# A change to a kernel

A Trainium2 kernel in Tile. Each change is traced through the code before it is run; then its result is given, and at the end why.

## The inputs

From the reference program:

~~~python
D_MODEL = 1024
BATCH = 1
SEQ = 512
DEPTH = 1
CHUNK = 128
RET_HEADS = 4
RET_DK = 128
RET_DV = 256
RET_QK_W = RET_HEADS * RET_DK
RET_V_W = RET_HEADS * RET_DV
SGU_GROUPS = 4
SGU_W = 1024
SGU_GW = SGU_W // SGU_GROUPS
D_FF = 2816
CONV_W = 3
ROPE_BASE = 10000.0
EPS = 1e-6
IN_SPLITS = (RET_QK_W, RET_QK_W, RET_V_W, RET_V_W, SGU_W, SGU_W, D_MODEL, D_MODEL)
IN_W = sum(IN_SPLITS)
kernel_name = "hybrid_retention_sgu_convffn_block"
_drawn_inputs = setup_inputs
def setup_inputs(seed: int = 0) -> dict:
    key = jax.random.key(seed)
    ks = jax.random.split(key, 20)
    f32 = jnp.float32
    nrm = lambda k, shape, s: jax.random.normal(k, shape, f32) * s
    gamma0 = 1.0 - 2.0 ** (-5.0 - np.arange(RET_HEADS, dtype=np.float32))
    logit0 = jnp.asarray(np.log(gamma0) - np.log1p(-gamma0), f32)
    return {
        "x": nrm(ks[0], (BATCH, SEQ, D_MODEL), 1.0),
        "g_pre_mix": 1.0 + nrm(ks[1], (D_MODEL,), 0.05),
        "w_in": nrm(ks[2], (D_MODEL, IN_W), D_MODEL ** -0.5),
        "ret_decay_logit": logit0[None, :] + nrm(ks[3], (2, RET_HEADS), 0.1),
        "sgu_ln_g": 1.0 + nrm(ks[4], (SGU_W,), 0.05),
        "sgu_ln_b": nrm(ks[5], (SGU_W,), 0.02),
        "w_spatial": nrm(ks[6], (SGU_GROUPS, CHUNK, CHUNK), CHUNK ** -0.5),
        "b_spatial": nrm(ks[7], (SGU_GROUPS, CHUNK), 0.02),
        "w_ret_o": nrm(ks[8], (RET_V_W, D_MODEL), RET_V_W ** -0.5),
        "w_sgu_o": nrm(ks[9], (SGU_W, D_MODEL), SGU_W ** -0.5),
        "w_out": nrm(ks[10], (D_MODEL, D_MODEL), D_MODEL ** -0.5),
        "g_post_mix": 1.0 + nrm(ks[11], (D_MODEL,), 0.05),
        "g_pre_ffn": 1.0 + nrm(ks[12], (D_MODEL,), 0.05),
        "w_up": nrm(ks[13], (D_MODEL, 2 * D_FF), D_MODEL ** -0.5),
        "conv_w": nrm(ks[14], (CONV_W, 2 * D_FF), CONV_W ** -0.5),
        "conv_b": nrm(ks[15], (2 * D_FF,), 0.02),
        "w_down": nrm(ks[16], (D_FF, D_MODEL), D_FF ** -0.5),
        "g_post_ffn": 1.0 + nrm(ks[17], (D_MODEL,), 0.05),
    }
def setup_inputs(seed=0):
    import zlib
    import numpy as np
    out = dict(_drawn_inputs(seed))
    spreads = {}
    factors = {'sgu_ln_b': 4.193, 'b_spatial': 4.633, 'conv_b': 3.396}
    for name, (base, spread) in spreads.items():
        noise = np.random.default_rng([zlib.crc32(name.encode()), seed]).standard_normal(out[name].shape)
        drawn = base * np.exp(spread * noise) if base else spread * noise
        out[name] = __import__('jax').numpy.asarray(drawn.astype(out[name].dtype))
    for name, factor in factors.items():
        out[name] = (out[name] * factor).astype(out[name].dtype)
    return out
~~~

## The kernel

This version passes the check below. Parts that the changes do not touch are left out, as marked.

~~~python
from contextlib import ExitStack, nullcontext
import numpy as np
import concourse.bass as bass
import concourse.tile as tile
from concourse import mybir
from concourse.masks import make_identity
from concourse._compat import with_exitstack
F32 = mybir.dt.float32
F32R = mybir.dt.float32r
AF = mybir.ActivationFunctionType
ALU = mybir.AluOpType
P = 128
D = 1024
S = 512
NT = S // P
KD = D // P
DFF = 2816
NF = DFF // P
H = 4
DK = 128
DV = 256
EPS = 1e-6
NW = 146
U0, GATE0, GATE1 = 32, 40, 72
LOOK = 4
NBLK = 60
WARM = 18
RES_OUT = 6
DOWN0 = NW - NF
DP = 9
WHOLE = NF - 2 * DP
EAGER = 5
WIDE = 7
ADDED = (0, 2)
UP0 = DOWN0 - 2 * NF
EARLY = 4
COUPLES = [(i, i + 1) for i in range(4, 20, 2)]
PRE, LNG, LNB = 0, 8, 16
CW, CB = 24, 24 + 3 * 2 * NF
DEC = CB + 2 * NF
NPAR = DEC + 8
@with_exitstack
def tile_block(ctx: ExitStack, tc, xT, x, wall, par, cs, wsp, bsp, gpost, gpre, gffn, out):
    nc = tc.nc
    sb = ctx.enter_context(tc.tile_pool(name="sb", bufs=1))
    pp = ctx.enter_context(tc.tile_pool(name="pp", bufs=8, space=bass.MemoryType.PSUM))
    dp_ = ctx.enter_context(tc.tile_pool(name="dp", bufs=1, space=bass.MemoryType.DRAM))
    uid = [0]
    def nm(s):
        uid[0] += 1
        return f"{s}_{uid[0]}"
    def blk(dt=F32, n="blk", shape=(P, S)):
        return sb.tile(list(shape), dt, tag="blk", bufs=NBLK, name=nm(n))
    def two(dt=F32R, n="two"):
        return sb.tile([P, 2 * S], dt, tag="two", bufs=8, name=nm(n))
    def tmp(n="tmp", shape=(P, S)):
        return sb.tile(list(shape), F32, tag="tmp", bufs=6, name=nm(n))
    def halves(n):
        return [blk(n=n), blk(n=n)]
    def small(n, w, bufs=2):
        return sb.tile([P, w], F32, tag=n, bufs=bufs, name=nm(n))
    def ps(shape=(P, S)):
        return pp.tile(list(shape), F32, tag="ps", name=nm("ps"))
    def const(n, shape):
        return sb.tile(list(shape), F32, tag=n, bufs=1, name=n)
    def copy(o, i):
        nc.scalar.activation(out=o, in_=i, func=AF.Copy)
    def as32(t):
        return t.bitcast(F32)
    def split(hi, lo, src):
        copy(hi, src)
        return nc.vector.tensor_sub(lo, src, as32(hi))
    RES1 = NW - 22 - 44
    RES0 = RES1 - RES_OUT
    FORMS = ("B11", "B21", "T1", "T2", "T3", "T4", "B22")
    units = []
    i = 0
    while i < NW:
# ... lines 79 to 82 left out
        elif GATE0 <= i < GATE1:
            units += pair[:4] + [("blk", i + 2)] + pair[4:] + [("blk", i + 3)]
            i += 4
        elif i == UP0 + 2 * COUPLES[0][0]:
            for a, b in COUPLES:
                pair = [(f, UP0 + 2 * a) for f in FORMS]
                units += pair[:4] + [("blk", UP0 + 2 * b)] + pair[4:] + [("blk", UP0 + 2 * b + 1)]
            i = UP0 + 2 * COUPLES[-1][1] + 2
        elif i == DOWN0:
            for _ in range(2):
# ... lines 93 to 97 left out
        else:
            units.append(("blk", i))
            i += 1
    w_ready, w_pos, w_held, w_raw, w_low, w_behind = {}, [0, 0], [0], {}, {}, []
    def raw_tile():
        return sb.tile([P, 1024], F32, tag="raw", bufs=4, name=nm("raw"))
    def slot(n, at=0, w=1024):
        return sb.tile([P, 1088], F32R, tag="w4", bufs=9, name=nm(n))[:, at : at + w]
    def w_block(i):
        raw = raw_tile() if i else raw0
        resident = RES0 <= i < RES1
        if i > 0:
            nc.sync.dma_start(raw, wall[i])
        if resident:
            hi, lo = [], []
            for c in range(2):
                h_, l_ = blk(F32R, "wh"), blk(F32R, "wl")
                split(h_, l_, raw[:, c * S : (c + 1) * S])
                hi.append(h_)
                lo.append(l_)
        else:
            at = 48 if i >= DOWN0 else 16 if UP0 <= i < UP0 + EARLY else 0
            hi, lo = slot("wh", at), slot("wl", at)
            if i == 0:
                pieces = [slice(0, P), slice(P, S), slice(S, 2 * S)]
                for f in pieces:
                    if f.start:
                        nc.sync.dma_start(raw[:, f], wall[i, :, f])
                    (nc.vector.tensor_copy if f.start == 0 else copy)(hi[:, f], raw[:, f])
                for f in pieces:
                    nc.vector.tensor_sub(lo[:, f], raw[:, f], as32(hi[:, f]))
            else:
                split(hi, lo, raw)
        return hi, lo
    def w_form(form, i):
        if form == "B11":
            a, b = raw_tile(), raw_tile()
            nc.sync.dma_start(a, wall[i])
            nc.sync.dma_start(b, wall[i + 1])
            w_raw["B11"], w_raw["B12"] = a[:, :S], a[:, S:]
            w_raw["B22"], w_raw["B21"] = b[:, :S], b[:, S:]
# ... lines 139 to 144 left out
        elif form == "T4":
            nc.gpsimd.tensor_tensor(out=w_raw["T4"], in0=w_raw["T2"], in1=w_raw["B21"], op=ALU.add)
        w = slot("wf", 0, 1088)
        head = form in FORMS[:4]
        at = S + 16 if (i == GATE0 if head else i == U0) or U0 < i < GATE0 else S + 48
        hi, lo = w[:, at : at + S], w[:, 16 : S + 16]
        split(hi, lo, w_raw[form])
        return hi, lo
    def w_down(form, i):
        if form == "q":
# ... lines 155 to 157 left out
        else:
            b, raw = w_raw["q"], raw_tile()
            two = "p (n c) -> p n c"
            with tc.issue_after(w_behind[0]) if w_behind and i > DOWN0 + DP + WHOLE // 2 + 1 else nullcontext():
                nc.vector.tensor_tensor(
                    out=raw[:, :512].rearrange(two, n=2), in0=b[:, :512].rearrange(two, n=2),
# ... lines 164 to 167 left out
        w = 768 if form == "q" else 1024
        hi, lo = slot("dh", 16 if i == DOWN0 else 48, w), slot("dl", 48, w)
        if w_behind:
            copy(hi, raw)
            with tc.issue_after(w_behind[0]):
                nc.vector.tensor_sub(lo, raw, as32(hi))
        else:
            w_low[form, i] = split(hi, lo, raw).ins
        return hi, lo
    def w_unit(u):
        return w_block(u[1]) if u[0] == "blk" else (w_down if u[0] in "qt" else w_form)(*u)
    def w_size(u):
        return 2 if u[0] in ("blk", "q", "t") else 1
    def w_next():
        u = units[w_pos[1]]
        w_ready[w_pos[1]] = w_unit(u)
        w_pos[1] += 1
        return w_size(u)
    def w_get(look=LOOK, most=99):
        i = w_pos[0]
        w_pos[0] += 1
        room = 2 * look + (2 if w_size(units[i]) == 2 else 0)
        n = sum(w_size(u) for u in units[i : w_pos[1]])
        while w_pos[1] < len(units) and (w_pos[1] <= i or n + w_size(units[w_pos[1]]) <= min(most, max(room, 9 if look == LOOK else 0))):
            n += w_next()
        return w_ready.pop(i)
    def mm3(o, ah, al, bh, bl, start, stop):
        nc.tensor.matmul(o, ah, bh, start=start, stop=False)
        nc.tensor.matmul(o, ah, bl, start=False, stop=False)
        nc.tensor.matmul(o, al, bh, start=False, stop=stop)
    part = const("part", [P, NPAR + 16])[:, :NPAR]
    nc.scalar.dma_start(part, par)
    raw0 = raw_tile()
    nc.scalar.dma_start(raw0[:, 0:P], wall[0, :, 0:P])
    wact = const("wact", [P, 16])
    warm = blk(n="warm", shape=(P, P))
    nc.vector.memset(warm, 0.0)
    w16 = warm.bitcast(mybir.dt.bfloat16)
    copy(wact, warm[:, 0:16])
    def col(i):
        return part[:, i : i + 1]
    xh, xl, xp2, xg = [], [], [], {}
    def load_x(k):
        t = tmp("xT")
        nc.sync.dma_start(t, xT[k])
        if k % 2 == 0:
            xp2.append((two(n="xh"), two(n="xl")))
        h_, l_ = (a[:, k % 2 * S : (k % 2 + 1) * S] for a in xp2[-1])
        nc.scalar.activation(out=h_, in_=t, func=AF.Copy, scale=col(PRE + k))
        xh.append(h_)
        xl.append(l_)
        return t
    def x_low(k, t):
        nc.vector.scalar_tensor_tensor(
            out=xl[k], in0=t, scalar=col(PRE + k), in1=as32(xh[k]), op0=ALU.mult, op1=ALU.subtract
        )
    def x_scaled(k, t):
        xg[k] = blk(n="xg")
        nc.scalar.activation(out=xg[k], in_=t, func=AF.Copy, scale=col(PRE + k))
    hold = raw_tile()
    nc.vector.memset(hold[:, 0:16], 0.0)
    qk = [ps() for _ in range(8)]
    for _ in range(WARM):
        nc.tensor.matmul(qk[7][:, 0 : 2 * P], w16[:, 0:P], w16, start=True, stop=True)
    xts = []
    for k in range(KD):
        xt = load_x(k)
        xts.append(xt)
        if k:
            x_low(k, xt)
        if k == 2:
            copy(hold[:, 0:16], as32(xl[1])[:, 0:16])
        wh, wl = w_get(1 if k < 4 else LOOK)
        if k == 0:
            x_low(k, xt)
            for half in range(2):
                for a, b in ((wh, xh), (wl, xh), (wh, xl)):
                    for m in range(4 * half, 4 * half + 4):
                        nc.tensor.matmul(
                            qk[m], a[:, m * P : (m + 1) * P], b[0], start=a is wh and b is xh, stop=False
                        )
            continue
        if k > 1 and (k - 2) % 4 < 2:
            x_scaled(k - 2, xts[k - 2])
        for m in range(8):
            c = slice(m * P, (m + 1) * P)
            mm3(qk[m], wh[:, c], wl[:, c], xh[k], xl[k], False, k == KD - 1)
    T0, T1 = slice(0, 256), slice(256, 512)
    forms = {n: [] for n in ("S1", "S2", "S3", "S4")}
    def x_forms(k, a=None, b=None, forms=forms):
        a, b = a or xg[k], b or xg[k + 4]
        s_ = blk(n="xs")
        nc.vector.tensor_sub(s_[:, T0], a[:, T1], b[:, T1])
        nc.vector.tensor_sub(s_[:, T1], s_[:, T0], a[:, T0])
        nc.vector.tensor_sub(a[:, T0], a[:, T0], a[:, T1])
        nc.vector.tensor_add(a[:, T1], b[:, T0], s_[:, T1])
        for names, s_ in (("S1", "S2"), s_), (("S3", "S4"), a):
            h_, l_ = blk(F32R, "sh"), blk(F32R, "sl")
            split(h_, l_, s_)
            for n, t in zip(names, (T0, T1)):
                forms[n].append((h_[:, t], l_[:, t]))
    ident = const("ident", [P, P])
    make_identity(nc, ident)
    ones = const("ones", [P, P])
    nc.gpsimd.memset(ones, 1.0)
    wst = blk(n="wst")
    nhalf = const("nhalf", [P, 16])
    nc.gpsimd.memset(nhalf, -0.5)
    def rsqrt(o, v, scale, w):
        t = small("rs", 16, 4)
        nc.gpsimd.tensor_scalar(
            out=t[:, :w], in0=v, scalar1=scale, scalar2=EPS, op0=ALU.mult, op1=ALU.add
        )
        nc.gpsimd.tensor_tensor(out=o, in0=t[:, :w], in1=nhalf[:, :w], op=ALU.pow)
    ss = const("ss", [P, 16])
    for t in range(NT):
        for n in range(2):
            xt = blk(n="x0")
            nc.sync.dma_start(xt, x[t, :, n * S : (n + 1) * S])
            nc.scalar.activation(
                out=xt, in_=xt, func=AF.Square, accum_out=ss[:, 4 * n + t : 4 * n + t + 1]
            )
    nc.vector.tensor_add(ss[:, :NT], ss[:, :NT], ss[:, NT : 2 * NT])
    rstd = const("rstd", [P, NT])
    rsqrt(rstd, ss[:, :NT], 1.0 / D, NT)
    for k in range(2):
        x_forms(k)
    lgt = part[:, DEC : DEC + 8]
    la, lb, lc, lg = (const(n, [P, 8]) for n in ("la", "lb", "lc", "lg"))
    v = nc.vector
    v.tensor_scalar(out=la, in0=lgt, scalar1=-1.0, scalar2=None, op0=ALU.mult)
    v.tensor_tensor(out=la, in0=la, in1=lgt, op=ALU.min)
    nc.scalar.activation(out=la, in_=la, func=AF.Exp)
    v.tensor_scalar(out=lb, in0=la, scalar1=2.0, scalar2=None, op0=ALU.add)
    v.reciprocal(out=lb, in_=lb)
    v.tensor_mul(la, la, lb)
    v.tensor_mul(lb, la, la)
    v.tensor_scalar(out=lc, in0=lb, scalar1=1.0 / 21, scalar2=None, op0=ALU.mult)
    for c in range(19, 1, -2):
        v.scalar_tensor_tensor(
            out=lc, in0=lc, scalar=1.0 / c, in1=lb, op0=ALU.add, op1=ALU.mult
        )
    v.scalar_tensor_tensor(out=lc, in0=lc, scalar=1.0, in1=la, op0=ALU.add, op1=ALU.mult)
    v.tensor_scalar(out=lg, in0=lgt, scalar1=0.0, scalar2=None, op0=ALU.min)
    v.scalar_tensor_tensor(
        out=lg, in0=lc, scalar=-2.0, in1=lg, op0=ALU.mult, op1=ALU.add
    )
    v.tensor_scalar(out=lg[:, 4:8], in0=lg[:, 4:8], scalar1=-1.0, scalar2=None, op0=ALU.mult)
    raw = []
    for m in range(8):
        t = blk(n="qkraw")
        if m % 2:
            nc.vector.tensor_copy(t, qk[m])
        else:
            copy(t, qk[m])
        raw.append(t)
    rb = ps()
    for t in range(NT):
        nc.tensor.matmul(
            rb[:, t * P : (t + 1) * P],
            rstd[:, t : t + 1].to_broadcast([P, P]),
            ident,
            start=True,
            stop=True,
        )
    rbc = blk(n="rbc")
# ... lines 334 to 340 left out
    def iota(o, pattern, base, mult):
        nc.gpsimd.iota(
            o, pattern=pattern, base=base, channel_multiplier=mult,
            allow_small_or_imprecise_dtypes=True,
        )
    (dp, dn), (xp, xn) = halves("dd"), halves("xx")
    def clip(o, i, op):
        v.tensor_scalar(out=o, in0=i, scalar1=0.0, scalar2=None, op0=op)
    iota(dp.rearrange("p (i n) -> p i n", i=2), [[-P, 2], [1, 256]], 0, -1)
    clip(dn, dp, ALU.min)
    clip(dp, dp, ALU.max)
    iota(xp, [[1, S]], -255, 0)
    iota(xn, [[1, S]], -256, 0)
    clip(xp, xp, ALU.max)
    clip(xn, xn, ALU.min)
    ze = const("ze", [P, NT])
    iota(ze[:, 0:2], [[-P, 2]], 255, -1)
    iota(ze[:, 2:4], [[-P, 2]], 0, -1)
    zt = const("zt", [P, H, NT])
    for h in range(H):
        v.tensor_scalar(out=zt[:, h, 0:2], in0=ze[:, 0:2], scalar1=lg[:, h : h + 1], scalar2=None, op0=ALU.mult)
        v.tensor_scalar(out=zt[:, h, 2:4], in0=ze[:, 2:4], scalar1=lg[:, 4 + h : 5 + h], scalar2=None, op0=ALU.mult)
    nc.scalar.activation(out=zt, in_=zt, func=AF.Exp)
    v.tensor_scalar(out=zt, in0=zt, scalar1=DK ** -0.5, scalar2=None, op0=ALU.mult)
    def powers(o, p, n, h):
        v.tensor_scalar(out=o, in0=p, scalar1=lg[:, h : h + 1], scalar2=None, op0=ALU.mult)
        v.scalar_tensor_tensor(
            out=o, in0=n, scalar=lg[:, 4 + h : 5 + h], in1=o, op0=ALU.mult, op1=ALU.add
        )
        nc.scalar.activation(out=o, in_=o, func=AF.Exp)
        return o
    def rotary(m):
        a, b = blk(n="rot"), tmp("rb")
        v.tensor_mul(a, raw[m], cosr)
        v.tensor_mul(b[0:64], raw[m][64:128], sinr[64:128])
        v.tensor_mul(b[64:128], raw[m][0:64], sinr[0:64])
        v.tensor_add(a, a, b)
        return a
    def parts(src, n):
        h_, l_ = blk(F32R, n), blk(F32R, n)
        split(h_, l_, src)
        return h_, l_
    hd = {}
    def prep(h):
        k = rotary(4 + h)
        kp = parts(k, "k")
        q = rotary(h)
        qp = parts(q, "q")
        xi = powers(tmp("xi"), xp, xn, h)
        v.tensor_mul(q, q, xi)
        hd[h] = [qp, kp, parts(q, "qx"), k]
    def k_rows(h):
        k = hd[h][3]
        p = ps()
        for t in range(NT):
            nc.tensor.transpose(p[:, t * P : (t + 1) * P], k[:, t * P : (t + 1) * P], ident)
        kt = tmp("kt")
        v.tensor_mul(
            kt.rearrange("p (t d) -> p t d", t=NT),
            p.rearrange("p (t d) -> p t d", t=NT),
            zt[:, h, :, None].to_broadcast([P, NT, P]),
        )
        hd[h][3] = parts(kt, "kz")
    def t_group():
        acc = [ps() for _ in range(NT)]
        for kp in range(4):
            wh, wl = w_get()
            for t in range(NT):
                c = slice(t * P, (t + 1) * P)
                for kk in range(2):
                    k = 2 * kp + kk
                    f = slice(kk * S, (kk + 1) * S)
                    nc.tensor.matmul(acc[t], xh[k][:, c], wh[:, f], start=k == 0, stop=False)
                    nc.tensor.matmul(acc[t], xh[k][:, c], wl[:, f], start=False, stop=False)
                    nc.tensor.matmul(acc[t], xl[k][:, c], wh[:, f], start=False, stop=k == KD - 1)
            yield acc
    vh, vl = {}, {}
    def v_evac(acc, nh):
        for t in range(NT):
            h_, l_ = blk(F32R, "vh"), blk(F32R, "vl")
            nc.scalar.activation(out=h_, in_=acc[t], func=AF.Copy, scale=rstd[:, t : t + 1])
            v.scalar_tensor_tensor(
                out=l_, in0=acc[t], scalar=rstd[:, t : t + 1], in1=as32(h_),
                op0=ALU.mult, op1=ALU.subtract,
            )
            vh[t, nh], vl[t, nh] = h_, l_
# ... lines 427 to 430 left out
    o_sb = {}
    mv = const("mv", [P, NT, H, 2])
    orstd = const("orstd", [P, H, NT])
    def scores(h):
        (qh, ql), (kh, kl) = hd[h][:2]
        dec = powers(tmp("dec"), dp, dn, h)
        sm = []
        for c in range(2):
            s = ps()
            n = slice(c * 256, (c + 1) * 256)
            for i in range(2):
                m = slice((2 * c + i) * P, (2 * c + i + 1) * P)
                mm3(s[:, i * 256 : (i + 1) * 256], kh[:, m], kl[:, m], qh[:, n], ql[:, n], True, True)
            m = tmp("sm")
            v.scalar_tensor_tensor(
                out=m, in0=s, scalar=DK ** -0.5, in1=dec, op0=ALU.mult, op1=ALU.mult
            )
            sm.append(parts(m, "sm"))
        return sm
    def states(h):
        nh, e = h // 2, slice((h % 2) * DV, (h % 2 + 1) * DV)
        kh, kl = hd[h][3]
        s = ps()
        for d in range(2):
            for i in range(2):
                t = 2 * d + i
                c = slice(t * P, (t + 1) * P)
                mm3(s[:, d * DV : (d + 1) * DV], kh[:, c], kl[:, c], vh[t, nh][:, e], vl[t, nh][:, e],
                    i == 0, i == 1)
        return parts(s, "st")
    def values(h, sm, st):
        nh, e = h // 2, slice((h % 2) * DV, (h % 2 + 1) * DV)
        xh_, xl_ = hd[h][2]
        for n2 in range(2):
            o = ps()
            for nn in range(2):
                n = 2 * n2 + nn
                oo = o[:, nn * DV : (nn + 1) * DV]
                for i in range(2):
                    c = slice(i * 256 + nn * P, i * 256 + (nn + 1) * P)
                    t = 2 * n2 + i
                    mm3(oo, sm[n2][0][:, c], sm[n2][1][:, c], vh[t, nh][:, e], vl[t, nh][:, e],
                        i == 0, False)
                c = slice(n * P, (n + 1) * P)
                d = slice((1 - n2) * DV, (2 - n2) * DV)
                mm3(oo, xh_[:, c], xl_[:, c], st[0][:, d], st[1][:, d], False, True)
            for nn in range(2):
                n = 2 * n2 + nn
# ... lines 479 to 492 left out
    svz = {}
    sst = const("sst", [P, NT, 2, 6])
    smv = const("smv", [P, NT, 2])
    srstd = const("srstd", [P, NT])
    def sv_evac(acc, nh):
        for t in range(NT):
            z = blk(n="sv")
            nc.scalar.activation(
                out=z, in_=acc[t], func=AF.Gelu_apprx_tanh, scale=rstd[:, t : t + 1]
            )
            v.bn_stats(out=sst[:, t, nh, :], in_=z)
            svz[t, nh] = z
        if nh == 1:
            for t in range(NT):
                v.bn_aggr(out=smv[:, t, :], in_=sst[:, t].rearrange("p a b -> p (a b)"))
            rsqrt(srstd, smv[:, :, 1], 1.0, NT)
    def sv_norm():
        for t in range(NT):
            for q in range(2):
                z = svz[t, q]
                v.tensor_scalar(
                    out=z, in0=z, scalar1=smv[:, t, 0:1], scalar2=srstd[:, t : t + 1],
                    op0=ALU.subtract, op1=ALU.mult,
                )
    ogh, ogl = [], []
    def transposed(src, hi, lo):
        for f in range(4):
            p = ps()
            for t in range(NT):
                nc.tensor.transpose(p[:, t * P : (t + 1) * P], src[t][:, f * P : (f + 1) * P], ident)
            h_, l_ = blk(F32R, "gh"), blk(F32R, "gl")
            split(h_, l_, p)
            hi.append(h_)
            lo.append(l_)
    def g_evac(acc, nh):
        for t in range(NT):
            g = tmp("g")
            nc.scalar.activation(out=g, in_=acc[t], func=AF.Silu, scale=rstd[:, t : t + 1])
            v.tensor_mul(o_sb[t, nh], o_sb[t, nh], g)
    def g_turn(nh):
        transposed([o_sb[t, nh] for t in range(NT)], ogh, ogl)
    for h in range(H):
        gen = t_group()
        k_rows(h)
        sm = scores(h)
        acc = next(gen)
        st = states(h)
        next(gen)
        if h + 1 < H:
            prep(h + 1)
        values(h, sm, st)
        for _ in gen:
            pass
        (v_evac, sv_evac, sv_evac, g_evac)[h](acc, (1, 0, 1, 0)[h])
    for n, acc in enumerate(t_group()):
        if n == 0:
            g_turn(0)
        if n < 2:
            for k in (n + 2, n + 6):
                t = tmp("xT")
                nc.gpsimd.dma_start(t, xT[k])
                x_scaled(k, t)
            x_forms(n + 2)
    sv_norm()
    g_evac(acc, 1)
    def f_block(ah, al, n, between=None):
        wh, wl = w_get()
        o = ps()
        for k in range(n):
            if between and k == n // 2:
                between()
            c = slice(k * P, (k + 1) * P)
            mm3(o, wh[:, c], wl[:, c], ah[k], al[k], k == 0, k == n - 1)
        return o
    def x_act(k, t):
        return xh[k][:, t], xl[k][:, t]
    class Pair:
        def __init__(self, func, alloc, act=x_act, forms=forms, scale=None):
            self.func, self.t, self.scale = func, [alloc(), alloc()], scale
            self.act, self.forms = act, forms
            self.b = [ps() for _ in range(3)]
        def product(self, b, act, first, w=None):
            wh, wl = w or w_get()
            o = self.b[b][:, T0]
            for k in range(4):
                c = slice(k * P, (k + 1) * P)
                h_, l_ = act(k)
                for n, (w_, a_) in enumerate(((wh, h_), (wh, l_), (wl, h_))):
                    nc.tensor.matmul(
                        o, w_[:, c], a_, start=first and k == n == 0, stop=k == 3 and n == 2,
                        skip_group_check=True,
                    )
            return o
        def x(self, first, t):
            return lambda k: self.act(first + k, t)
        def s(self, n):
            return lambda k: self.forms[n][k]
        def part1(self):
            c0, c1 = self.t
            o = self.product(0, self.x(0, T0), True)
            copy(c0[:, T0], o)
            o = self.product(1, self.x(4, T0), True)
            v.tensor_add(c0[:, T0], o, c0[:, T0])
            self.product(2, self.s("S1"), True)
            o = self.product(0, self.s("S2"), False)
            copy(c1[:, T0], o)
            if self.scale is not None:
                v.tensor_mul(c0[:, T0], c0[:, T0], self.scale[:, T0])
        def part2(self):
            c0, c1 = self.t
            o = self.product(0, self.s("S3"), False)
            copy(c1[:, T1], o)
            v.tensor_sub(c1[:, T1], self.b[2][:, T0], c1[:, T1])
            self.w = w_get(), w_get()
        def part3(self):
            c0, c1 = self.t
            o = self.product(0, self.x(4, T1), False, self.w[0])
            if self.scale is None:
                copy(c0[:, T1], o)
            else:
                v.tensor_mul(c0[:, T1], o, self.scale[:, T1])
                nc.scalar.activation(out=c0, in_=c0, func=self.func)
            o = self.product(2, self.s("S4"), False, self.w[1])
            v.tensor_sub(c1[:, T0], o, c1[:, T0])
            if self.scale is not None:
                v.tensor_mul(c1, c1, self.scale)
                nc.scalar.activation(out=c1, in_=c1, func=self.func)
    nc.sync.dma_start(wst, wsp)
    bst = blk(n="bst")
    nc.gpsimd.dma_start(bst, bsp.rearrange("g p -> (g p)")[None, :].to_broadcast([P, S]))
    rws = blk(n="rws")
    def row_sums():
        rw = ps()
        nc.tensor.matmul(rw, ones, wst, start=True, stop=True)
        copy(rws, rw)
    uT, late = [], None
    for j in range(KD // 2):
        p = Pair(AF.Gelu_apprx_tanh, lambda: blk(n="u"), scale=rbc)
        p.part1()
        if late:
            late.part3()
        else:
            g_turn(1)
            row_sums()
        p.part2()
        late = p
        uT += p.t
    yh, yl = [], []
    def mix(j):
        gs = slice((j // 2) * P, (j // 2 + 1) * P)
        add = tmp("add", (P, P))
        v.scalar_tensor_tensor(
            out=add, in0=rws[:, gs], scalar=col(LNB + j), in1=bst[:, gs],
            op0=ALU.mult, op1=ALU.add,
        )
        o = ps()
        for t in range(NT):
            nc.tensor.matmul(
                o[:, t * P : (t + 1) * P],
                svz[t, j // 4][:, (j % 4) * P : (j % 4 + 1) * P],
                wst[:, gs],
                start=True,
                stop=True,
            )
        m = tmp("mix")
        v.scalar_tensor_tensor(
            out=m.rearrange("p (t q) -> p t q", t=NT),
            in0=o.rearrange("p (t q) -> p t q", t=NT),
            scalar=col(LNG + j),
            in1=add[:, None, :].to_broadcast([P, NT, P]),
            op0=ALU.mult,
            op1=ALU.add,
        )
        v.tensor_mul(uT[j], m, uT[j])
        h_, l_ = blk(F32R, "yh"), blk(F32R, "yl")
        split(h_, l_, uT[j])
        yh.append(h_)
        yl.append(l_)
    def gated_pair(ah, al, late=None):
        p = Pair(AF.Sigmoid, lambda: tmp("sig"), scale=rbc)
        p.part1()
        if late:
            late.part3()
        o = [f_block(ah, al, KD)]
        p.part2()
        o.append(f_block(ah, al, KD, p.part3))
        return zip(o, p.t)
    r = []
    for j in range(KD // 2):
        for o, t in gated_pair(ogh, ogl, late if j == 0 else None):
            b = blk(n="r")
            v.tensor_mul(b, o, t)
            r.append(b)
        mix(2 * j)
        mix(2 * j + 1)
    mh, ml = [], []
    for j in range(KD // 2):
        for i, (o, t) in enumerate(gated_pair(yh, yl)):
            v.tensor_mul(t, o, t)
            nc.gpsimd.tensor_tensor(out=t, in0=t, in1=r[2 * j + i], op=ALU.add)
            h_, l_ = blk(F32R, "mh"), blk(F32R, "ml")
            split(h_, l_, t)
            mh.append(h_)
            ml.append(l_)
    def bcast(src, n):
        t = halves(n)
        for i in range(2):
            nc.gpsimd.dma_start(t[i], src[None, i * S : (i + 1) * S].to_broadcast([P, S]))
        return t
    class Down:
        def __init__(self, ah, al, nk, res):
            self.a, self.nk, self.res = (ah, al), nk, res
            self.acc = [[ps(), ps()] for _ in range(NT)]
            for k in range(nk - res):
                wh, wl = w_get()
                for t in range(NT):
                    for n in range(2):
                        f = slice(n * S, (n + 1) * S)
                        self.mms(t, k, n, wh[:, f], wl[:, f])
            self.held = [w_get() for _ in range(res)]
        def mms(self, t, k, n, bh, bl):
            c = slice(t * P, (t + 1) * P)
            ah, al = self.a[0][k][:, c], self.a[1][k][:, c]
            o = self.acc[t][n]
            nc.tensor.matmul(o, ah, bh, start=k == 0, stop=False)
            nc.tensor.matmul(o, ah, bl, start=False, stop=False)
            nc.tensor.matmul(o, al, bh, start=False, stop=k == self.nk - 1)
        def finish(self, t, n):
            for i, (wh, wl) in enumerate(self.held):
                self.mms(t, self.nk - self.res + i, n, wh[n], wl[n])
            return self.acc[t][n]
    def mean_square(q, i, p):
        j = tmp("junk")[:, : p.shape[-1]]
        nc.scalar.activation(out=j, in_=p, func=AF.Square, scale=D ** -0.5, accum_out=q[:, i : i + 1])
    def row_scale(q):
        s_, o = small("qs", 1, 4), small("qr", 1, 4)
        i = v.scalar_tensor_tensor(
            out=s_, in0=q[:, 0:1], scalar=EPS, in1=q[:, 1:2], op0=ALU.add, op1=ALU.add
        )
        nc.gpsimd.tensor_tensor(out=o, in0=s_, in1=nhalf[:, 0:1], op=ALU.pow)
        return o, i
    gpm, gpf = bcast(gpost, "gpm"), bcast(gpre, "gpr")
    h2h, h2l = ([two(n=n).rearrange("p (i s) -> p i s", i=2) for _ in range(4)] for n in ("h2h", "h2l"))
    h2r = [[blk(n="h2r") for _ in range(4)] for _ in range(2)]
    x1 = [[dp_.tile([P, S], F32, tag=f"x1_{t}{n}", name=f"x1_{t}{n}") for n in range(2)] for t in range(NT)]
    def norms(t, acc):
        xt = halves("x1")
        for n in range(2):
            nc.sync.dma_start(xt[n], x[t, :, n * S : (n + 1) * S])
        q = small("q", 2, 4)
        for n in range(2):
            mean_square(q, n, acc[n])
        sc, _ = row_scale(q)
        q = small("q", 2, 4)
        for n in range(2):
            z = tmp("z")
            v.scalar_tensor_tensor(
                out=z, in0=acc[n], scalar=sc, in1=gpm[n], op0=ALU.mult, op1=ALU.mult
            )
            v.tensor_add(xt[n], xt[n], z)
            mean_square(q, n, xt[n])
            nc.gpsimd.dma_start(x1[t][n], xt[n])
            if n == 0 and t in ADDED:
                nc.gpsimd.dma_start(out[t, :, 0:S], xt[0])
        return xt, q
    def scaled(xt, q):
        sc, _ = row_scale(q)
        zs = []
        for n in range(2):
            z = tmp("xn")
            v.scalar_tensor_tensor(
                out=z, in0=xt[n], scalar=sc, in1=gpf[n], op0=ALU.mult, op1=ALU.mult
            )
            zs.append(z)
        return zs
    def turn(t, zs):
        g, c = t // 2, slice((t % 2) * P, (t % 2 + 1) * P)
        raws = []
        for n in range(2):
            p = ps()
            for f in range(4):
                nc.tensor.transpose(p[:, f * P : (f + 1) * P], zs[n][:, f * P : (f + 1) * P], ident)
            for i in range(2):
                hi, lo = (h[2 * n + i][:, :, t * P : (t + 1) * P] for h in (h2h, h2l))
                raw = h2r[g][2 * n + i].rearrange("p (i n) -> p i n", i=2)[:, :, c]
                pf = p[:, 2 * i * P : 2 * (i + 1) * P].rearrange("p (i n) -> p i n", i=2)
                copy(hi, pf)
                low = v.tensor_sub(lo, pf, as32(hi))
                raws.append((raw, pf))
        for raw, pf in raws:
            copy(raw, pf)
        return low
    def h2(k, t):
        return tuple(h[k // 2][:, k % 2, t] for h in (h2h, h2l))
    h2forms = {n: [None] * 4 for n in ("S1", "S2", "S3", "S4")}
    def h2_parts(n, i, src):
        h_, l_ = blk(F32R, "sh"), blk(F32R, "sl")
        split(h_, l_, src)
        for j in range(2):
            f = slice(j * 256, (j + 1) * 256)
            h2forms[n][2 * i + j] = h_[:, f], l_[:, f]
    def h2_sums(i):
        a0, b0, a1, b1 = h2r[0][i], h2r[0][i + 2], h2r[1][i], h2r[1][i + 2]
        v.tensor_sub(b1, a1, b1)
        v.tensor_sub(a1, a0, a1)
        v.tensor_sub(a0, b1, a0)
        v.tensor_add(b0, b0, a0)
        for n, t in zip(("S1", "S2", "S3", "S4"), (b1, a0, a1, b0)):
            h2_parts(n, i, t)
    def h2_block(w, o, q, between=None):
        wh, wl = w
        for k in range(KD):
            if between and k == KD // 2:
                between()
            c = slice(k * P, (k + 1) * P)
            mm3(o[:, q], wh[:, c], wl[:, c], *h2(k, q), k == 0, k == KD - 1)
    def up_block(between=None):
        (wh, wl), o = w_get(), ps()
        for k in range(KD):
            if between and k == KD // 2:
                between()
            c = slice(k * P, (k + 1) * P)
            mm3(o, wh[:, c], wl[:, c], *h2(k, slice(0, S)), k == 0, k == KD - 1)
        return o
    early_w, early_o = [], []
    def early(e, q, between=None):
        if q == 0:
            early_w.append(w_get(1))
            early_o.append(ps())
        h2_block(early_w[e], early_o[e], (T0, T1)[q], between)
    dn_ = Down(mh, ml, KD, RES_OUT)
    zs = {}
    for t in range(NT):
        acc = [dn_.finish(t, 0)]
        if t > 1:
            low = turn(t - 2, zs[t - 2])
        if t == 3:
            with tc.issue_after(low.ins):
                zs[2] = scaled(*xq)
        acc.append(dn_.finish(t, 1))
        xq = norms(t, acc)
        if t != 2:
# ... lines 835 to 839 left out
    for e in range(EARLY):
        early(e, 1)
    gp, dforms = [], []
    def conv(o, m):
        c = tmp("cv")
        nc.scalar.activation(
            out=c, in_=o, func=AF.Identity, scale=col(CW + 3 * m + 1), bias=col(CB + m)
        )
        v.scalar_tensor_tensor(
            out=c[:, 1:S], in0=o[:, 0 : S - 1], scalar=col(CW + 3 * m), in1=c[:, 1:S],
            op0=ALU.mult, op1=ALU.add,
        )
        v.scalar_tensor_tensor(
            out=c[:, 0 : S - 1], in0=o[:, 1:S], scalar=col(CW + 3 * m + 2), in1=c[:, 0 : S - 1],
            op0=ALU.mult, op1=ALU.add,
        )
        return c
    def gated(ca, cb):
        nc.scalar.activation(out=ca, in_=ca, func=AF.Gelu_apprx_tanh)
        gp.append(blk(n="gp"))
        v.tensor_mul(gp[-1], ca, cb)
    def two_parts(t, wide=False):
        if wide:
            w = two(n="fw")
            h_, l_ = w[:, :S], w[:, S:]
        else:
            h_, l_ = blk(F32R, "fh"), blk(F32R, "fl")
        split(h_, l_, t)
        return h_, l_
    def down_forms(j):
        a, b = gp[2 * j], gp[2 * j + 1]
        first = blk(F32R, "fa")
        split(first[:, T0], first[:, T1], a[:, T0])
        s_ = blk(n="fs")
        v.tensor_sub(s_[:, T0], a[:, T1], b[:, T1])
        v.tensor_sub(s_[:, T1], s_[:, T0], a[:, T0])
        v.tensor_sub(a[:, T0], a[:, T0], a[:, T1])
        v.tensor_add(a[:, T1], b[:, T0], s_[:, T1])
        bh, bl = two_parts(b, j >= WIDE)
        sh, sl = two_parts(s_, j >= WIDE)
        th, tl = two_parts(a, j >= WIDE)
        dforms.append({
            "A11": (first[:, T0], first[:, T1]), "A12": (bh[:, T0], bl[:, T0]), "A22": (bh[:, T1], bl[:, T1]),
            "S1": (sh[:, T0], sl[:, T0]), "S2": (sh[:, T1], sl[:, T1]),
            "S3": (th[:, T0], tl[:, T0]), "S4": (th[:, T1], tl[:, T1]),
        })
    def tile_done(i, o):
        gated(*(conv(t, 2 * i + s_) for s_, t in enumerate(o)))
        if i < COUPLES[-1][1]:
            if i in (7, 11, 13, 17):
                down_forms(len(dforms))
        elif len(dforms) < EAGER:
            down_forms(len(dforms))
    couples = dict(COUPLES)
    i = 0
    while i < NF:
        if i in couples:
# ... lines 897 to 899 left out
            p.part2()
            o.append(up_block(p.part3))
            tile_done(i, p.t)
            tile_done(i + 1, o)
            i += 2
        else:
            o = []
            for e in (2 * i, 2 * i + 1):
                o.append(early_o[e] if e < EARLY else up_block())
            if i < 2:
                h2_sums(i)
# ... lines 911 to 913 left out
    UNITS = (("q", 0, "A11"), ("q", 2, "A12"), ("q", 1, "S4"), ("t", 0, "S1"), ("t", 2, "S2"), ("t", 1, "S3"), ("t", 3, "A22"))
    M1, M2, M3, M5, M6, M7, M4, M8 = range(8)
    whole = []
    def products(m, j, steps={}, one=False):
        for n, (unit, at, act) in enumerate(UNITS):
            if n in (0, 3):
                wh, wl = w_get(most=9 if one and j == DP - 1 else 99)
            if j == 0 and n not in m:
                m[n] = ps()
            f = slice(at * 256, (at + 1) * 256)
            ah, al = dforms[j][act]
            for t in range(2):
                c = slice(t * P, (t + 1) * P)
                o = m[n][:, t * 256 : (t + 1) * 256]
                for i, (a_, w_) in enumerate(((ah, wh), (ah, wl), (al, wh))):
                    nc.tensor.matmul(
                        o, a_[:, c], w_[:, f], start=j == t == i == 0,
                        stop=j == DP - 1 and i == 2 and n not in (M2, M3, M4), skip_group_check=True,
                    )
            steps.get(n, lambda: None)()
    def add_whole(m, t, g, w, last=False, banks=(0, 1)):
        wh, wl = w
        c = slice(t * P, (t + 1) * P)
        for n in banks:
            b = ((M2, M3), (M4, M8))[t // 2][n]
            o = m[b][:, (t % 2) * 256 : (t % 2 + 1) * 256]
            for k in range(2):
                f = slice(k * S + n * 256, k * S + (n + 1) * 256)
                ah, al = whole[2 * g + k]
                for i, (a_, w_) in enumerate(((ah, wh), (ah, wl), (al, wh))):
                    nc.tensor.matmul(
                        o, a_[:, c], w_[:, f], start=b == M8 and t == 2 and g == k == i == 0,
                        stop=last and k == 1 and i == 2, skip_group_check=True,
                    )
    m = {}
# ... lines 949 to 952 left out
    def after7():
        v.tensor_add(e1, m[M7], uu)
        v.tensor_sub(yy, m[M5], e1)
        w_behind.append(v.tensor_sub(c12, m[M5], uu).ins)
    def after4(yy=yy):
        v.tensor_add(c21, m1[M4], e0)
        v.tensor_add(c12, c12, e3)
        v.tensor_add(c22, c22, yy)
# ... lines 961 to 966 left out
    for j in range(DP):
        products(m, j, steps if j == DP - 1 else {}, True)
        if j + 1 < DP:
            with tc.issue_after(w_low["t", DOWN0 + j + 1]):
                for kind, i in {0: later[:1], 1: later[1:3], 2: later[3:4], 3: later[4:6], 4: later[6:7], 5: later[7:]}.get(j, ()):
                    if kind == "w":
                        whole.append(two_parts(gp[2 * DP + i], i > 1))
                    else:
                        down_forms(i)
# ... lines 976 to 984 left out
    def first_share(t):
        zg.append(blk(n="zg"))
        for i in range(2):
            src = c4[2 * (t // 2) + i][:, (t % 2) * 256 : (t % 2 + 1) * 256]
            j = tmp("junk")
            nc.scalar.activation(out=j[:, :256], in_=src, func=AF.Square, scale=D ** -0.5, accum_out=qn[t][:, 2 + i : 3 + i])
            v.tensor_mul(zg[t][:, i * 256 : (i + 1) * 256], src, gpf[0][:, i * 256 : (i + 1) * 256])
        v.tensor_add(qn[t][:, 0:1], qn[t][:, 2:3], qn[t][:, 3:4])
# ... lines 993 to 995 left out
    def after6():
        v.tensor_add(uu, m[M6], e1)
        v.tensor_sub(xx, m[M5], uu)
    def after7():
        v.tensor_add(uu, m[M7], uu)
        v.tensor_sub(yy, m[M5], uu)
# ... lines 1002 to 1011 left out
    PIECES = [whole_rows, ((0, 256), (256, 512), (512, 1024)), whole_rows, ((0, 512), (512, 768), (768, 1024))]
    def rows(t, sc, z, xt, some=(0, 1, 2)):
        last = t == NT - 1
        for i, (a, b) in enumerate(PIECES[t]):
            if i not in some or a == 0 and t in ADDED:
                continue
            f = slice(a % S, a % S + b - a)
            o = z[a // S][:, f]
            v.scalar_tensor_tensor(
                out=o, in0=o, scalar=sc, in1=xt[a // S][:, f], op0=ALU.mult, op1=ALU.add
            )
            (nc.scalar if last and i == 1 else nc.sync).dma_start(out[t, :, a:b], o)
# ... lines 1024 to 1033 left out
    for t in (0, 2, 1, 3):
        last = t == NT - 1
        xt = xs[t]
# ... lines 1037 to 1062 left out
        with tc.issue_after(qs.ins):
            if wait:
                rows(*wait, (1, 2) if last else (0, 1))
        wait = (t, sc, (zg[t], zs_), xt)
    rows(*wait)
def _parts(a, n, w):
    k = a.shape[0] // P
    return a.reshape(k, P, n, w).transpose(2, 1, 0, 3).reshape(n, P, k * w)
def _rows(a):
    return a.reshape(a.shape[0] // P, P, a.shape[1])
def _pairs(a):
    return a.reshape(4, 2, P, S).transpose(0, 2, 1, 3).reshape(4, P, 2 * S)
def _inter(a, b):
    return np.stack([a, b], 1).reshape(2 * a.shape[0], *a.shape[1:])
def _two(a):
    b = _parts(a, 8, P).reshape(4, 2, P, 2, S)
    return np.stack([
        np.concatenate([b[:, 0, :, 0], b[:, 1, :, 0]], -1), np.concatenate([b[:, 1, :, 1], b[:, 0, :, 1]], -1),
    ], 1)
def _up(a):
    for i, _ in COUPLES:
        b, c = a[2 * i].reshape(P, 2, S), a[2 * i + 1].reshape(P, 2, S)
        a[2 * i : 2 * i + 2] = np.stack([
            np.concatenate([b[:, 0], c[:, 0]], -1), np.concatenate([c[:, 1], b[:, 1]], -1),
        ])
    return a
def _gates(a, w):
    return np.concatenate([_two(a), _parts(w, 8, P).reshape(4, 2, P, 1024)], 1).reshape(16, P, 1024)
def _quads(a):
    b = a.reshape(DP, 2, P, 2, 256)
    return np.concatenate([b[:, 0, :, 0], b[:, 1, :, 1], b[:, 1, :, 0], b[:, 0, :, 1]], -1)
def _down(a):
    r = 2 * DP * P
    return np.concatenate([
        p for n in range(2) for c in [a[:, n * S : (n + 1) * S]]
        for p in (_quads(c[:r]), c[r:].reshape(WHOLE // 2, 2, P, S).transpose(0, 2, 1, 3).reshape(-1, P, 1024))
    ])
def _cols(a):
    return np.ascontiguousarray(a.reshape(-1, P).T)
def _rope():
    half = DK // 2
    inv = (1.0 / (np.float32(10000.0) ** (np.arange(half, dtype=np.float32) / np.float32(half)))).astype(np.float32)
    ang = (np.arange(S, dtype=np.float32)[None, :] * inv[:, None]).astype(np.float32).astype(np.float64)
    c, s = np.cos(ang), np.sin(ang)
    return np.stack([np.concatenate([c, c]), np.concatenate([s, -s])]).astype(np.float32)
def kernel(**inputs):
# ... lines 1109 to 1130 left out
    par = np.concatenate([
        _cols(i["g_pre_mix"]), _cols(i["sgu_ln_g"]), _cols(i["sgu_ln_b"]), cw, cb,
        np.broadcast_to(i["ret_decay_logit"].reshape(1, 8), (P, 8)),
    ], 1)
# ... lines 1135 to 1148 left out
    args = [
        nc.dram_tensor(n, a.shape, mybir.dt.from_np(a.dtype), kind="ExternalInput").ap()
        for n, a in arrays.items()
    ]
    o = nc.dram_tensor("out", (NT, P, D), F32, kind="ExternalOutput").ap()
# ... lines 1154 to 1158 left out
~~~

## The check

Each version is built for the chip and then run in the instruction-level simulator with its race detector on. The run must end, and the outputs must be finite and agree with the reference within bounds. A version can fail by a data race, a semaphore race, a deadlock, NaN or inf, wrong values, a read of memory that it has not written, or a refusal by the build. The simulator fills memory that was never written with NaN and refuses most reads of bytes that still belong to an earlier tile. Tile gives a tile its slot at its first write; tiles of one tag take their slots in the order in which the code first writes them, while other ready work may be reordered; a deadlock over slots is found when the kernel is built. The race detector takes semaphore waits and drains, with what follows from them, as order. Queue order serves between TensorE's matmuls and transposes, except in the row-tile case below; on another engine it does not order a compute instruction's write after an earlier compute instruction's read, whatever the distance. It also counts as data races, when nothing orders them, two engines on one PSUM bank and 32-partition quadrant, reads included; two matmuls from different row tiles of one tiling mode into one bank and quadrant; and two Pool instructions in which different Q7 cores both read or both write the same 16 partitions, the cores being counted from each operand's start partition. A wait on an engine's compute instruction covers its earlier compute instructions. Most reads of SBUF or PSUM bytes last written under another tensor's name are refused, padding included.

## Change 1, to the kernel above

~~~diff
--- before.py
+++ after.py
@@ -23,7 +23,8 @@
 NW = 146
 U0, GATE0, GATE1 = 32, 40, 72
 LOOK = 4
-NBLK = 60
+NBLK = 48
+NODD = 6
 WARM = 18
 RES_OUT = 6
 DOWN0 = NW - NF
@@ -51,6 +52,8 @@
         return f"{s}_{uid[0]}"
     def blk(dt=F32, n="blk", shape=(P, S)):
         return sb.tile(list(shape), dt, tag="blk", bufs=NBLK, name=nm(n))
+    def odd(low, dt=F32, n="odd", shape=(P, S)):
+        return sb.tile(list(shape), dt, tag="odd" + "hl"[low], bufs=NODD, name=nm(n))
     def two(dt=F32R, n="two"):
         return sb.tile([P, 2 * S], dt, tag="two", bufs=8, name=nm(n))
     def tmp(n="tmp", shape=(P, S)):
@@ -199,8 +202,10 @@
     nc.scalar.dma_start(part, par)
     raw0 = raw_tile()
     nc.scalar.dma_start(raw0[:, 0:P], wall[0, :, 0:P])
-    wact = const("wact", [P, 16])
-    warm = blk(n="warm", shape=(P, P))
+    warm = odd(False, n="warm", shape=(P, P))
+    wact, nhalf = const("wact", [P, 16]), const("nhalf", [P, 16])
+    odd(True, n="none")
+    ss, zt, la, lb = const("ss", [P, 16]), const("zt", [P, H, NT]), const("la", [P, 8]), const("lb", [P, 8])
     nc.vector.memset(warm, 0.0)
     w16 = warm.bitcast(mybir.dt.bfloat16)
     copy(wact, warm[:, 0:16])
@@ -271,7 +276,6 @@
     ones = const("ones", [P, P])
     nc.gpsimd.memset(ones, 1.0)
     wst = blk(n="wst")
-    nhalf = const("nhalf", [P, 16])
     nc.gpsimd.memset(nhalf, -0.5)
     def rsqrt(o, v, scale, w):
         t = small("rs", 16, 4)
@@ -279,10 +283,9 @@
             out=t[:, :w], in0=v, scalar1=scale, scalar2=EPS, op0=ALU.mult, op1=ALU.add
         )
         nc.gpsimd.tensor_tensor(out=o, in0=t[:, :w], in1=nhalf[:, :w], op=ALU.pow)
-    ss = const("ss", [P, 16])
     for t in range(NT):
         for n in range(2):
-            xt = blk(n="x0")
+            xt = odd(n, n="x0")
             nc.sync.dma_start(xt, x[t, :, n * S : (n + 1) * S])
             nc.scalar.activation(
                 out=xt, in_=xt, func=AF.Square, accum_out=ss[:, 4 * n + t : 4 * n + t + 1]
@@ -293,7 +296,7 @@
     for k in range(2):
         x_forms(k)
     lgt = part[:, DEC : DEC + 8]
-    la, lb, lc, lg = (const(n, [P, 8]) for n in ("la", "lb", "lc", "lg"))
+    lc, lg = const("lc", [P, 8]), const("lg", [P, 8])
     v = nc.vector
     v.tensor_scalar(out=la, in0=lgt, scalar1=-1.0, scalar2=None, op0=ALU.mult)
     v.tensor_tensor(out=la, in0=la, in1=lgt, op=ALU.min)
@@ -356,7 +359,6 @@
     ze = const("ze", [P, NT])
     iota(ze[:, 0:2], [[-P, 2]], 255, -1)
     iota(ze[:, 2:4], [[-P, 2]], 0, -1)
-    zt = const("zt", [P, H, NT])
     for h in range(H):
         v.tensor_scalar(out=zt[:, h, 0:2], in0=ze[:, 0:2], scalar1=lg[:, h : h + 1], scalar2=None, op0=ALU.mult)
         v.tensor_scalar(out=zt[:, h, 2:4], in0=ze[:, 2:4], scalar1=lg[:, 4 + h : 5 + h], scalar2=None, op0=ALU.mult)
@@ -377,7 +379,8 @@
         v.tensor_add(a, a, b)
         return a
     def parts(src, n):
-        h_, l_ = blk(F32R, n), blk(F32R, n)
+        still = n in ("k", "kz", "sm", "qx")
+        h_, l_ = (odd(low, F32R, n) if still else blk(F32R, n) for low in (False, True))
         split(h_, l_, src)
         return h_, l_
     hd = {}
@@ -533,8 +536,8 @@
         transposed([o_sb[t, nh] for t in range(NT)], ogh, ogl)
     for h in range(H):
         gen = t_group()
+        sm = scores(h)
         k_rows(h)
-        sm = scores(h)
         acc = next(gen)
         st = states(h)
         next(gen)
@@ -618,9 +621,9 @@
                 v.tensor_mul(c1, c1, self.scale)
                 nc.scalar.activation(out=c1, in_=c1, func=self.func)
     nc.sync.dma_start(wst, wsp)
-    bst = blk(n="bst")
+    bst = odd(False, n="bst")
     nc.gpsimd.dma_start(bst, bsp.rearrange("g p -> (g p)")[None, :].to_broadcast([P, S]))
-    rws = blk(n="rws")
+    rws = odd(True, n="rws")
     def row_sums():
         rw = ps()
         nc.tensor.matmul(rw, ones, wst, start=True, stop=True)
@@ -680,7 +683,7 @@
     r = []
     for j in range(KD // 2):
         for o, t in gated_pair(ogh, ogl, late if j == 0 else None):
-            b = blk(n="r")
+            b = odd(len(r) % 2, n="r")
             v.tensor_mul(b, o, t)
             r.append(b)
         mix(2 * j)
@@ -733,7 +736,7 @@
         return o, i
     gpm, gpf = bcast(gpost, "gpm"), bcast(gpre, "gpr")
     h2h, h2l = ([two(n=n).rearrange("p (i s) -> p i s", i=2) for _ in range(4)] for n in ("h2h", "h2l"))
-    h2r = [[blk(n="h2r") for _ in range(4)] for _ in range(2)]
+    h2r = [[odd(k, n="h2r") for _ in range(4)] for k in range(2)]
     x1 = [[dp_.tile([P, S], F32, tag=f"x1_{t}{n}", name=f"x1_{t}{n}") for n in range(2)] for t in range(NT)]
     def norms(t, acc):
         xt = halves("x1")
@@ -856,7 +859,8 @@
         return c
     def gated(ca, cb):
         nc.scalar.activation(out=ca, in_=ca, func=AF.Gelu_apprx_tanh)
-        gp.append(blk(n="gp"))
+        late = len(gp) >= 2 * EAGER and len(gp) < 2 * EAGER + 2 * NODD
+        gp.append(odd(len(gp) % 2, n="gp") if late else blk(n="gp"))
         v.tensor_mul(gp[-1], ca, cb)
     def two_parts(t, wide=False):
         if wide:
~~~

### Trace

**Step 1, the hunks in order.**
- Constants: tag `blk` goes from 60 slots to 48, and `NODD = 6` is new.
- `odd(low, ...)`: tags `oddh` and `oddl`, 6 slots each, [128, 512] in 4-byte types.
- `warm` moves to `oddh`. An `oddl` tile "none" is created and never written. `nhalf`, `ss`, `zt`, `la`, `lb` are only declared earlier.
- `x0` moves to the odd tags, 4 tiles each.
- `parts`: names k, kz, sm, qx move to the odd tags; q and st stay in `blk`.
- The head loop calls `scores(h)` before `k_rows(h)`.
- `bst` goes to `oddh` and `rws` to `oddl`. `r` alternates, 4 each. `h2r[0]` is in `oddh`, `h2r[1]` in `oddl`.
- `gated`: gp 10..21 go to the odd tags; gp 0..9 stay in `blk`.

**Step 2, space and early declarations.** A slot is 512 x 4 = 2048 bytes per partition. Twelve leave `blk` and twelve appear under odd, so the total is unchanged. `nhalf` is still written by `nc.gpsimd.memset(nhalf, -0.5)` before `rsqrt` reads it. `ss` gets its bytes from `accum_out`, and `zt`, `la`, `lb` keep their first writes. "none" is never written, so it takes no slot. `"hl"[low]` receives only 0, 1, False or True. The memset, copy, DMA and tensor operands keep their engines and memory.

**Step 3, odd tags in the heads.** Per head and tag the order is now k, qx (from `prep`), sm, sm (`scores`), kz (`k_rows`). Is there a cycle at `prep(1)`? Head 0 holds k0, qx0, sm0, sm1, kz0, which is 5. k1 takes the sixth slot. qx1 waits for k0, whose last reader is `scores(0)`, already earlier in the code. `values(0)` then frees sm0, sm1 and qx0 before head 1's sm tiles. The middle and last heads repeat this; head 3 has no following `prep`. No cycle there.

**Step 4, the swap.** `scores` reads `hd[h][:2]`. `k_rows` reads entry 3 and replaces it, and `states` reads the replacement afterwards. `t_group()` is a generator, so its banks are still taken at `next(gen)`. `scores` takes two banks and `k_rows` one, and values are unaffected.

**Step 5, odd tags later.** `bst` plus four r gives 5 in `oddh`; `rws` plus four r gives 5 in `oddl`. h2r is written in `turn` (partly left out), 4 per tag, after the second gate loop has read r. `h2_sums` runs at i = 0 and 1, before gp 10. Then gp 10, 12, ..., 20 fill `oddh` and gp 11, ..., 21 fill `oddl`: six each, an exact fit, with nothing in these tags afterwards.

**Step 6, `blk` around the gates.** At the last `gl` of `g_turn(1)` the live tiles are: forms 4 x 4 = 16, gh/gl 16, svz 8, rbc, wst, and u 2, which makes 44; the o_sb tiles (if they are `blk`; their allocation is left out) have had their last reads by then. Then u 0..5 bring the count to 16 + 16 + 8 + 2 + 6 = 48, and u 6 asks for a 49th. Is that a closed cycle? The svz tiles for nh = 0 are freed by the matmuls of `mix(0)`..`mix(3)`. Those need neither u 6 nor a new `blk` tile, and r is now in the odd tags. The pending u pair holds three banks and leaves five, which a gate pair (three) and its two `f_block` outputs fill. Reordered ready work can therefore free slots here. This place alone proves nothing, so the search continues where tiles have to live together.

**Step 7, `blk` in the down projection.** Count one `down_forms(j)` from its printed lines. `first = blk(F32R, "fa")` is one. `two_parts(b, ...)`, `two_parts(s_, ...)`, `two_parts(a, ...)` are six more while `j >= WIDE` is false. With `WIDE = 7`, entries j = 0..6 keep 7 `blk` tiles each in `dforms`, and j = 7 and 8 keep one each, their other parts being in tag `two`. `fs` is temporary.
- After j = 0: 7.
- After j = 4 (`EAGER = 5`): 35.
- After j = 5: 42.
- After j = 6: 49.

The tag has 48 slots. The first two `whole` entries, with `i > 1` false, need four more, and j = 7 and 8 two more: 55 in total. Before the change 60 slots held these; the slots given to gp 10..21 now bear other tags and cannot serve them.

**Step 8, can an early entry be released in time?** Entry 0 is read by `products(m, 0)`. Is it read again? `_down` lays out weights with `for n in range(2)` over the two column halves, the units at `DOWN0` are queued `for _ in range(2)`, and `m1[M4]` appears in `after4`. Both column halves multiply the same activations, so a second run of `products` reads every `dforms[j]`. Its call sits in left-out lines, but the two halves and `m1` leave that as its role.

Could that second run's j = 0 be moved ahead of `down_forms(6)`? `m[n] = ps()` takes seven banks for the first run, each accumulating from j = 0 to j = DP - 1 = 8. `pp` has 8 buffers. The second run's j = 0 needs seven accumulators of its own, and at most one bank is free. Banks are released only after the first run's final products at j = 8, which need `dforms[6]`, `dforms[7]` and `dforms[8]`.

**Step 9, the circle.** The last tile of `down_forms(6)` (at the latest) waits for a `blk` slot. All 48 hold parts of entries 0..6. These wait for the second run's reads, the second run waits for PSUM banks, the banks wait for `products(m, 6)`, and that waits for the missing tile. Other `blk` tiles alive then, such as `fs` or the source a (gp 12, in odd), do not loosen this; any extra `blk` tile moves the stop earlier. Reordering cannot open it, since every edge is a data or slot dependency.

**Step 10, remaining places.** The late `gp` tiles are written by `v.tensor_mul(gp[-1], ca, cb)` before any read, under their own names. No matmul, bank or semaphore is added by hand, so no race or stale read appears from the printed lines.

**Step 11, weighing.** The odd tags fit everywhere, space is unchanged, and the gate phase is tight but has a way out. The down phase needs 49 coexisting `blk` tiles from `dforms` 0..6 alone against `NBLK = 48`, on every schedule. The forecast is a slot deadlock found when the kernel is built.

Verdict before the run: it deadlocks (chance of passing: 4 in 100).

### Result

The version deadlocked.

~~~text
DeadlockException: Deadlock detected!
Tile fh_1275_7525 (needed by I-7527, InstActivation from kernel.py::70) is waiting for a slot of tag 'blk' of pool 'sb' (bufs=48); all of that tag's slots are held by fa_1050_6187, fa_1087_6417, fa_1153_6857, fa_1190_7078, fa_1252_7384, fa_1273_7517, fa_984_5747, fh_1052_6195, fh_1054_6199, fh_1056_6203, fh_1089_6425, fh_1091_6429, fh_1093_6433, fh_1155_6865, fh_1157_6869, fh_1159_6873, fh_1192_7086, fh_1194_7090, fh_1196_7094, fh_1242_7320, fh_1250_7380, fh_1254_7392, fh_1256_7396, fh_1258_7400, fh_986_5755, fh_988_5759, fh_990_5763, fl_1053_6196, fl_1055_6200, fl_1057_6204, fl_1090_6426, fl_ [cut]
Tile dl_1312_7800 (needed by I-7802, InstTensorTensor from kernel.py::75) is waiting for a slot of tag 'w4' of pool 'sb' (bufs=9); all of that tag's slots are held by dh_1289_7622, dh_1297_7671, dh_1300_7695, dh_1308_7744, dh_1311_7799, dl_1290_7623, dl_1298_7672, dl_1301_7696, dl_1309_7745.
Tile raw_1322_7930 (needed by I-7931, InstDMACopy from kernel.py::159) is waiting for a slot of tag 'raw' of pool 'sb' (bufs=4); all of that tag's slots are held by raw_1310_7797, raw_1313_7821, raw_1316_7853, raw_1319_7877.
If the tiles on a line above must be live at the same time, raise bufs= for their tag or give some of them another tag.
  line 1158, in kernel: with tile.TileContext(nc) as tc:
~~~

## Trying a fix

Steps 7 to 9 found this: fh_1275_7525 is the hi part after fa_1273_7517, the seventh fa, likely down_forms(6). The 48 blk slots hold form parts; the list is cut. Short-lived gp 10..21 took the twelve odd slots; twelve lasting form parts should.

~~~diff
--- before.py
+++ after.py
@@ -860,13 +860,12 @@
     def gated(ca, cb):
         nc.scalar.activation(out=ca, in_=ca, func=AF.Gelu_apprx_tanh)
-        late = len(gp) >= 2 * EAGER and len(gp) < 2 * EAGER + 2 * NODD
-        gp.append(odd(len(gp) % 2, n="gp") if late else blk(n="gp"))
+        gp.append(blk(n="gp"))
         v.tensor_mul(gp[-1], ca, cb)
-    def two_parts(t, wide=False):
+    def two_parts(t, wide=False, apart=False):
         if wide:
             w = two(n="fw")
             h_, l_ = w[:, :S], w[:, S:]
         else:
-            h_, l_ = blk(F32R, "fh"), blk(F32R, "fl")
+            h_, l_ = (odd(low, F32R, n) if apart else blk(F32R, n) for low, n in ((False, "fh"), (True, "fl")))
         split(h_, l_, t)
         return h_, l_
@@ -880,7 +879,7 @@
         v.tensor_sub(a[:, T0], a[:, T0], a[:, T1])
         v.tensor_add(a[:, T1], b[:, T0], s_[:, T1])
-        bh, bl = two_parts(b, j >= WIDE)
-        sh, sl = two_parts(s_, j >= WIDE)
-        th, tl = two_parts(a, j >= WIDE)
+        bh, bl = two_parts(b, j >= WIDE, j in (2, 3))
+        sh, sl = two_parts(s_, j >= WIDE, j in (2, 3))
+        th, tl = two_parts(a, j >= WIDE, j in (2, 3))
         dforms.append({
             "A11": (first[:, T0], first[:, T1]), "A12": (bh[:, T0], bl[:, T0]), "A22": (bh[:, T1], bl[:, T1]),
~~~

Entries 2 and 3 put six parts in each odd tag, after h2r is read. The lasting blk demand falls from 55 to 43, and down_forms(6) peaks at exactly 48 with gp 12..17, 20 and 21, just as the kernel before peaked at 60. Space is unchanged. The left-out tail may want blk slots that now free later, and races in the heads have not yet been tested; both weigh less than the exact count. Chance of passing: 77 in 100.

The patched version passed the check.

The pass confirms that 43 lasting `blk` parts fit and that the tail finds its slots. The patch cures the fault and adds no order; it gives up only the odd slots for gp 10..21. It was not run on a chip. "The 48 blk slots hold form parts" is inexact: one is likely `fs`, four likely `whole` parts. The exact peak of 48 and the 60 before rest on left-out order and were not measured. The tiles named do not give 48 together: entries 0 to 6 keep 37 `blk` parts, the first two `whole` entries 4, and the eight gp tiles make 49. The count comes to 48 only because gp 13 is read for the last time before entry 6's last two parts are written; it is lower still if the left-out order turns gp 20 into its `whole` part first, as the numbers in the tile names suggest.

## Why change 1 failed

The rule, stated in the message, is that a tile waits for a slot of its own tag: a free slot in `oddh` or `oddl` cannot serve `blk`. Before the change, `NBLK = 60` and `blk(n="gp")` protected these lines, since late `gp` tiles gave their slots back to the tag from which later form parts are taken.

On a chip. The build stops while the instructions are being ordered, so no program exists and nothing reaches a chip.

The trace in hindsight. The forecast was right, and step 7 decided it: 49 tiles for entries 0 to 6, 55 in all, against 48. Step 9 is false in "All 48 hold parts of entries 0..6": at most 43 are those, four are likely `whole` tiles and one likely `fs`. The stop comes at entry 6's first `fh`, within the step's "at the latest". The step also names gp 12 among the other `blk` tiles, while in that version gp 12 lies in `oddh` and takes no `blk` slot. Step 8 rested on left-out lines for the second run, as it admitted, and step 6 on the unseen allocation of `o_sb`. The patched version passed with the early odd tags and the order of `scores(h)` and `k_rows(h)` as the change set them, which agrees with steps 3 to 6.

To carry over. When slots of a shared tag are moved to separate tags, recount the shared tag in every later phase, including short-lived sources and temporaries: slots that used to return to that tag no longer do. Here the phase to count was the one whose operands likely stay for a second pass.
